# A change to a kernel

A Trainium2 kernel in raw Bass. Each change is traced through the code before it is run; then its result is given, and at the end why.

## The inputs

From the reference program:

~~~python
D_MODEL = 1024
BATCH = 1
SEQ = 512
DEPTH = 2
GRID_W = 64
CTX_LEN = 256
N_MIXERS = 2
N_ATTN_LAYERS = (DEPTH + 1) // 2
N_GLA_LAYERS = DEPTH // 2
ALPHA = (2.0 * DEPTH) ** 0.25
BETA = (8.0 * DEPTH) ** -0.25
LN_EPS = 1e-5
DIFF_HEADS = 8
DIFF_HEAD_DIM = D_MODEL // DIFF_HEADS // 2
Q_BLOCK = 128
ROPE_BASE = 10000.0
ROT_FREQS = DIFF_HEAD_DIM // 4
GLA_HEADS = 4
GLA_DK = D_MODEL // 2 // GLA_HEADS
GLA_DV = D_MODEL // GLA_HEADS
GLA_GATE_RANK = 16
GLA_TAU = 16.0
GLA_CHUNK = 64
N_EXPERTS = 16
N_GROUPS = 4
EXPERTS_PER_GROUP = N_EXPERTS // N_GROUPS
TOP_K = 2
D_EXPERT = D_MODEL // 2
MOE_BLOCK = 128
kernel_name = 'hybrid_diffattn_gla_grouped_moe_prefix'
_drawn_inputs = setup_inputs
def setup_inputs(seed: int = 0) -> dict:
    key = jax.random.key(seed)
    ks = jax.random.split(key, 24)
    def nrm(k, shape, scale):
        return jax.random.normal(k, shape, jnp.float32) * scale
    dk_tot = GLA_HEADS * GLA_DK
    dv_tot = GLA_HEADS * GLA_DV
    return {
        'x': nrm(ks[0], (BATCH, SEQ, D_MODEL), 1.0),
        'c': nrm(ks[1], (BATCH, D_MODEL), 1.0),
        'ctx': nrm(ks[2], (BATCH, CTX_LEN, D_MODEL), 1.0),
        'c_ctx': nrm(ks[3], (D_MODEL,), 1.0),
        'ada_w': nrm(ks[4], (DEPTH, D_MODEL, 6 * D_MODEL), D_MODEL ** -0.5),
        'ada_b': nrm(ks[5], (DEPTH, 6 * D_MODEL), 0.02),
        'ln_g': 1.0 + nrm(ks[6], (DEPTH, 2, D_MODEL), 0.02),
        'ln_b': nrm(ks[7], (DEPTH, 2, D_MODEL), 0.02),
        'attn_w_qkv': nrm(ks[8], (N_ATTN_LAYERS, D_MODEL, 3 * D_MODEL), D_MODEL ** -0.5),
        'attn_w_o': nrm(ks[9], (N_ATTN_LAYERS, D_MODEL, D_MODEL), BETA * D_MODEL ** -0.5),
        'attn_lambda': nrm(ks[10], (N_ATTN_LAYERS, 4, DIFF_HEAD_DIM), 0.1),
        'attn_subln_g': 1.0 + nrm(ks[11], (N_ATTN_LAYERS, 2 * DIFF_HEAD_DIM), 0.02),
        'gla_w_in': nrm(ks[12], (N_GLA_LAYERS, D_MODEL, 2 * dk_tot + 2 * dv_tot), D_MODEL ** -0.5),
        'gla_wg_down': nrm(ks[13], (N_GLA_LAYERS, 2, D_MODEL, GLA_GATE_RANK), D_MODEL ** -0.5),
        'gla_wg_up': nrm(ks[14], (N_GLA_LAYERS, 2, GLA_GATE_RANK, dk_tot), GLA_GATE_RANK ** -0.5),
        'gla_bg': nrm(ks[15], (N_GLA_LAYERS, 2, dk_tot), 0.1),
        'gla_norm_g': 1.0 + nrm(ks[16], (N_GLA_LAYERS, GLA_DV), 0.02),
        'gla_w_o': nrm(ks[17], (N_GLA_LAYERS, dv_tot, D_MODEL), BETA * dv_tot ** -0.5),
        'router_w': nrm(ks[18], (D_MODEL, N_EXPERTS), D_MODEL ** -0.5),
        'router_b': nrm(ks[19], (N_EXPERTS,), 0.01),
        'moe_w_gate': nrm(ks[20], (DEPTH, N_EXPERTS, D_MODEL, D_EXPERT), D_MODEL ** -0.5),
        'moe_w_up': nrm(ks[21], (DEPTH, N_EXPERTS, D_MODEL, D_EXPERT), D_MODEL ** -0.5),
        'moe_w_down': nrm(ks[22], (DEPTH, N_EXPERTS, D_EXPERT, D_MODEL), BETA * D_EXPERT ** -0.5),
    }
def setup_inputs(seed=0):
    import zlib
    import numpy as np
    out = dict(_drawn_inputs(seed))
    spreads = {}
    factors = {'attn_subln_g': 4.037, 'gla_bg': 2.956, 'gla_norm_g': 5.367}
    for name, (base, spread) in spreads.items():
        noise = np.random.default_rng([zlib.crc32(name.encode()), seed]).standard_normal(out[name].shape)
        drawn = base * np.exp(spread * noise) if base else spread * noise
        out[name] = jnp.asarray(drawn.astype(out[name].dtype))
    for name, factor in factors.items():
        out[name] = (out[name] * factor).astype(out[name].dtype)
    return out
~~~

## The kernel

This version passes the check below. Parts that the changes do not touch are left out, as marked.

~~~python
from contextlib import ExitStack
import math
import numpy as np
import concourse.bass as bass
from concourse import mybir
ALU = mybir.AluOpType
ACT = mybir.ActivationFunctionType
F32 = mybir.dt.float32
I32 = mybir.dt.int32
AX = mybir.AxisListType
P = 128
D = 1024
KC = D // P
SEQ, CTX = 512, 256
TOK = SEQ + CTX
LT, CT = SEQ // P, CTX // P
NT = LT + CT
ALPHA = 4.0 ** 0.25
EPS = 1e-5
HEADS, HD = 8, 64
# ... lines 21 to 36 left out
ROWC = 96
STREAM = [("ada", 0, j) for j in range(4)]
# ... lines 39 to 52 left out
ADA_ITEMS = [p for p, it in enumerate(STREAM) if it[0] == "ada"]
PLAIN = [*ADA_ITEMS[:4], 4, 5, 6, *ADA_ITEMS[4:12], 7, 8, 9, *ADA_ITEMS[12:]]
PLAIN += [GLA0 + j for j in (0, 1, 4, 2, 3, 5)]
ADA_PHASE = [0] * 4 + [1] * 8 + [2] * 12
ADA_FIRST = [0, 4, 12]
# ... lines 58 to 117 left out
def constants():
    ident = np.eye(P, dtype=np.float32)
# ... lines 120 to 135 left out
    cs = np.stack([np.cos(ang), np.sin(ang)], 1).astype(np.float32).reshape(P, 2 * SEQ)
# ... lines 137 to 151 left out
def build(nc, a, out, consts, dumps=None):
    dumps = dumps or {}
    stack = ExitStack()
    with stack:
        def sb(name, cols, dt=F32, parts=P):
            return stack.enter_context(nc.sbuf_tensor(name, [parts, cols], dt))
        def sem(name):
            return stack.enter_context(nc.semaphore(name))
# ... lines 160 to 163 left out
        cst = sb("cst", 4 * P + ROWC)
        cs = sb("cos_sin_or_masks", 8 * P)
# ... lines 166 to 169 left out
        bank = [banks[:, i * 512:(i + 1) * 512] for i in range(8)]
        score = [banks[:, i * 1536:(i + 1) * 1536] for i in range(2)]
        ident, rot, tri, ones = (cst[:, i * P:(i + 1) * P] for i in range(4))
# ... lines 173 to 175 left out
        modd = dram("mod_rows", [2, 2, 6 * D])
# ... lines 177 to 183 left out
        modc = [take(32) for _ in range(2)]
# ... lines 185 to 208 left out
        const_ld, x_ld, silu_c = sem("const_loaded"), sem("x_loaded"), sem("silu_c_done")
        ada_row = sem("ada_row_ready")
        adab_ld, ada_st = sem("ada_bias_loaded"), sem("ada_rows_stored")
        modc_ld = sem("mod_cols_loaded")
        xt_mm = sem("x_transposed")
        ht_l = sem("h_latent_ready")
        ht_c = sem("h_context_ready")
        S = {}
# ... lines 217 to 232 left out
        hT = A0[:, :].rearrange("p (c t) -> p c t", c=KC)
        xst = A1[:, :].rearrange("p (t n) -> p t n", t=NT)
# ... lines 235 to 238 left out
        PR = [A3[:, NT * 512 + i * 2 * TOK:NT * 512 + (i + 1) * 2 * TOK].rearrange("p (m k) -> p m k", m=2) for i in range(2)]
# ... lines 240 to 245 left out
        ADAT = [[A3[:, 1024:1536]], [half1[:, 0, :], half1[:, 1, :]], [A0[:, 4096 + i * 512:4608 + i * 512] for i in range(3)]]
        ADAB = [[A3[:, 1536:2048]], [half1[:, 2, :], half1[:, 3, :]], [A0[:, 2048 + i * 512:2560 + i * 512] for i in range(3)]]
# ... lines 248 to 267 left out
        DIAG = [A3[:, 4 * D + k * P:4 * D + (k + 1) * P] for k in range(2 * NT + 1)]
# ... lines 269 to 272 left out
        V1 = A1[:, :].rearrange("p (t n) -> p t n", t=NT)
        R1 = A2[:, 0:LT * D].rearrange("p (t n) -> p t n", t=LT)
        QK = A3[:, 0:4096].rearrange("p (h k t) -> p h k t", h=GH, k=2)
# ... lines 276 to 279 left out
        GB = [W[:, 0:2 * TOK].rearrange("p (d t) -> p d t", d=2) for W in (W0, W1)]
        LS = W0[:, 1536:3072].rearrange("p (d t) -> p d t", d=2)
        LVB = [x.rearrange("p (k t) -> p k t", k=2) for x in (W0[:, 3072:4096], W1[:, 1536:2560], W1[:, 2560:3584])]
        SD = [x.rearrange("p (b t) -> p b t", b=4) for x in (W1[:, 3584:4096], U[:, TOK + 512:TOK + 1024])]
        W2_ = slot(GLA0 + 10)
        TL = [x.rearrange("p (k t) -> p k t", k=4) for x in (A2[:, 4096:6144], W2_[:, 0:2048])]
        VARD = [W2_[:, 2048 + 768 * i:2816 + 768 * i].rearrange("p (k t) -> p k t", k=6) for i in range(2)]
        KXG = W2_[:, 3584:4096].rearrange("p (d t) -> p d t", d=2)
        HC = hT[:, :, SEQ:TOK]
        pair = lambda n: HC[:, n // 2, (n % 2) * P:(n % 2 + 1) * P]
        SO, VARO = [pair(n) for n in range(12)], [pair(12 + n) for n in range(4)]
        gdT = U[:, 0:TOK]
        wup = U[:, TOK:TOK + 512]
        wdn = U[:, TOK + 512:TOK + 1024].rearrange("p (c r) -> p c r", c=KC)
        cosT, sinT = cs[:, 0:SEQ], cs[:, SEQ:2 * SEQ]
        maskv = cs[:, :].rearrange("p (k t) -> p k t", k=8)
        def bcast_row(ap_1d, n):
            return ap_1d.unsqueeze(0).to_broadcast([P, n])
        def src_of(p):
            kind, l, j = STREAM[p]
# ... lines 300 to 307 left out
        def expert_load(eng, l, i, e, stream):
            q = MOEBASE[l] + 3 * stream + i
            if i < 2:
                src = a[("moe_w_up", "moe_w_gate")[i]][l].rearrange("e (p c) n -> p e (c n)", c=KC)
                src, dst = src[:, bass.ds(e, 1), :].rearrange("p e n -> p (e n)"), slot(q)
            else:
                src = a["moe_w_down"][l].rearrange("e (c p) n -> p e c n", c=4)
                src = src[:, bass.ds(e, 1), :, :].rearrange("p e c n -> p (e c) n")
                dst = slot(q).rearrange("p (c n) -> p c n", c=4)
            eng.dma_start(dst, src).then_inc(expert_ld[i] if stream else ring_ld[SLOT_OF[q]], 16)
        def expert_stream(eng, l, stream, passed):
            with eng.Fori(1, POS) as m:
                o = 28 * stream - 4
                e = eng.value_load(ldI[0:1, bass.ds(4 * m + o, 1)], min_val=2, max_val=NE - 1)
                for i, done in enumerate(("u_mm", "g_mm", "yd_mm")):
                    r = eng.value_load(ldI[0:1, bass.ds(4 * m + o + 1 + i, 1)], min_val=1, max_val=2 * MAXP[l])
                    eng.wait_ge(L[l][done], r)
                    eng.sem_inc(passed, 1)
                    expert_load(eng, l, i, e, stream)
        def used_value(p):
            return PLAIN.index(p) + 1
        vr_tiles = [(2, 4), (2, 5), (3, 4), (3, 5)] + [(j, t) for j in (4, 2, 3, 5) for t in range(LT)]
        vr_first = [[j for j, t in vr_tiles].index(j) for j in range(2, 6)]
        vr_last = [max(n for n in range(len(vr_tiles)) if vr_tiles[n][0] == j) for j in range(2, 6)]
        VR_CUT = [0, 2, 4, 6, 8, 9, 10, 11, 12]
# ... lines 333 to 338 stand in the diff
            for s in range(2):
                eng.dma_start(mvv[:, :, s, :], modd[l][s, 0:2 * D].rearrange("(v p c) -> p v c", v=2, c=KC)).then_inc(modc_ld, 16)
        def ffn_cols(eng, l):
            eng.wait_ge(ada_st, ADA_ROWS[1 + l])
            mvv = modf.rearrange("p (v s c) -> p v s c", v=2, s=2)
            for s in range(2):
                eng.dma_start(mvv[:, :, s, :], modd[l][s, 3 * D:5 * D].rearrange("(v p c) -> p v c", v=2, c=KC)).then_inc(S["modf_ld"], 16)
        def attn_units():
# ... lines 347 to 372 stand in the diff
                if kind == "moe":
                    i = j % 3
                    v = sp.value_load(finI[0:1, (0, 1, 2)[i]:(1, 2, 3)[i]], min_val=8, max_val=2 * MAXP[l] + 2)
                    sp.wait_ge(L[l][("u_mm", "g_mm", "yd_mm")[i]], v)
                    sp.sem_inc(S["passed"], 1)
                elif kind == "gap":
                    sp.wait_ge(S["go_mm"], 16)
                    sp.wait_ge(S["xres_ld"], 16 * (NT + LT))
# ... lines 381 to 385 left out
            def issue(p):
                if p >= RING:
                    free(p)
                sp.dma_start(slot(p), src_of(p) if STREAM[p][0] != "moe" else None).then_inc(ring_ld[SLOT_OF[p]], 16)
            for p in range(4):
                issue(p)
# ... lines 392 to 397 stand in the diff
                rows = (P, DV)[l] // KC
# ... lines 399 to 434 stand in the diff
                    sp.wait_ge(L[0]["tbl"], 1)
                    ffn_cols(sp, 1)
                    ln_columns(lnm, 1, 0)
                for p in range(GLA0, MOEBASE[1] if l else GLA0):
                    if p == GLA0 + 2:
                        sp.wait_ge(L[0]["pd_mm"], NT)
                    if STREAM[p][0] != "gap":
                        issue(p)
                    if p == GLA0:
                        sp.wait_ge(S["rope_done"], 16)
                        sp.wait_ge(S["yfill"], 32)
                        sp.dma_start(cs[:, :], consts[:, 4 * P + ROWC + 2 * SEQ:NCONST]).then_inc(S["mask_ld"], 16)
# ... lines 447 to 457 left out
            for q in range(len(STREAM) - RING, len(STREAM)):
                sp.wait_ge(ring_ld[SLOT_OF[q]], 16 * loads(q))
        @block.tensor
        def _(pe):
# ... lines 462 to 464 left out
            def ada(n, dst):
                p = ADA_ITEMS[n]
                w = slot(p).rearrange("p (c n) -> p c n", c=KC)
                ring_wait(p)
                for c in range(KC):
                    for q in range(4):
                        mm = pe.matmul(dst[32 * q:32 * q + 2, :], cw[:, c, :], w[:, c, q * P:(q + 1) * P],
# ... lines 472 to 485 stand in the diff
                    pe.wait_ge(S["ya_ld3"], 32)
                else:
                    pe.wait_ge(L[l][f"ya_ld{t % 3}"], after(l, f"ya_ld{t % 3}", 32 * (t // 3 + 1)))
            def weigh(t):
                fetched(0, t)
# ... lines 491 to 494 left out
                for h in range(2):
                    for k in range(2):
                        mm = pe.matmul(bank[4 + 2 * (t % 2) + h][:, :], DIAG[k * NT + t], yab[0][2 * (t % 3) + k][:, h * 512:(h + 1) * 512],
                                       start=(k == 0), stop=(k == 1))
                mm.then_inc(L[0]["pd_mm"], 1)
            def turn_x(t):
# ... lines 501 to 503 left out
                b = bank[0:2] if t in (0, 2) else bank[2:4]
                for c in range(KC):
                    mm = pe.transpose(b[c // 4][:, (c % 4) * P:(c % 4 + 1) * P],
                                      X[0][:, t, :].rearrange("p (q c) -> p c q", c=KC)[:, c, :], ident)
                mm.then_inc(S["t2_mm"], 1)
# ... lines 509 to 523 stand in the diff
                if hg:
                    pe.wait_ge(S["o_ev"], NT * 4 * hg)
                    pe.wait_ge(ada_row, 12)
                def rotate(i):
                    pe.wait_ge(S["qraw"], i + 1)
                    if i >= 2:
                        pe.wait_ge(S["rope_done"], i - 1)
                    pe.matmul(bank[4 + i % 2][:, :], rot, qraw[i % 2], start=True, stop=True).then_inc(S["rot_mm"], 1)
                for part in range(2):
                    p = base + part
                    ring_wait(p)
                    w = slot(p).rearrange("p (c n) -> p c n", c=KC)
                    for hb in range(4):
                        i = 8 * hg + 4 * part + hb
                        if i >= 2:
# ... lines 539 to 546 stand in the diff
                        mm.then_inc(S["proj_mm"], 1)
                        if i % 8:
                            rotate(i - 1)
                    pe.wait_ge(S["proj_mm"], 8 * hg + 4 * part + 4)
                    pe.sem_inc(ring_used, 1)
                rotate(8 * hg + 7)
# ... lines 553 to 555 left out
                for t in range(NT):
                    n = NT * hg + t
                    if t >= 2:
                        pe.wait_ge(S["v_ev"], n - 1)
                    for c in range(KC):
                        mm = pe.matmul(bank[6 + t % 2][:, :], hT[:, c, t * P:(t + 1) * P], w[:, c, :],
                                       start=(c == 0), stop=(c == KC - 1))
                    mm.then_inc(S["v_mm"], 1)
                pe.wait_ge(S["v_mm"], NT * (hg + 1))
# ... lines 565 to 569 left out
                pe.wait_ge(S["v_ev"], NT * (hg + 1))
                def scores(k):
# ... lines 572 to 576 left out
                    if k - 2 in ADA_UNITS[hg]:
                        pe.wait_ge(ada_row, ADA_UNITS[hg][k - 2][-1] + 1)
                    q = [qT[64 * m:64 * m + 64, hb, t * P:(t + 1) * P] for m in range(2)]
                    kl = [kT[64 * m:64 * m + 64, hb, 0:SEQ] for m in range(2)]
                    kc = [kT[64 * m:64 * m + 64, hb, SEQ:TOK] for m in range(2)]
                    if t < LT:
                        pe.matmul(b1[:, 0:CTX], q[0], kc[0], start=True, stop=True).then_inc(S["sc_half"], 1)
                        pe.matmul(b0[:, :], q[0], kl[0], start=True, stop=True)
                        pe.matmul(b2[:, :], q[1], kT[64:128, hb, CTX:TOK], start=True, stop=True)
                        pe.wait_ge(S["sc_half"], LT * (u // NT) + t + 1)
                        mm = pe.matmul(b1[:, CTX:2 * CTX], q[1], kl[1][:, 0:CTX], start=True, stop=True)
                    else:
                        pe.matmul(b0[:, 0:CTX], q[0], kc[0], start=True, stop=True)
                        mm = pe.matmul(b1[:, 0:CTX], q[1], kc[1], start=True, stop=True)
                    mm.then_inc(S["sc_mm"], 1)
                def turn_probs(k):
# ... lines 593 to 595 left out
                    if t < LT:
                        if u >= 1:
                            pe.wait_ge(S["at_ev_lo"], u)
                        for kb in range(4):
                            mm = pe.transpose(bank[6][:, kb * P:(kb + 1) * P], PR[k % 2][:, 0, kb * P:(kb + 1) * P], ident)
# ... lines 601 to 605 left out
                    for kb in (4, 5):
                        mm = pe.transpose(bank[7][:, (kb - 4) * P:(kb - 3) * P], PR[k % 2][:, 0, kb * P:(kb + 1) * P], ident)
                    mm.then_inc(S["at_mm"], 1)
                def av(k):
# ... lines 610 to 613 left out
                    blocks = list(range(NT)) if t < LT else [4, 5]
# ... lines 615 to 620 left out
                for k in range(len(units) + 1):
                    if k + 2 < len(units):
                        scores(k + 2)
                        for i, n in enumerate(ADA_UNITS[hg].get(k + 2, ())):
# ... lines 625 to 629 left out
            def mixer_out(l):
# ... lines 631 to 634 left out
                src = [oall, R1][l]
# ... lines 636 to 640 left out
                def turn_o(t):
# ... lines 642 to 646 left out
                    turn(src[:, t, :]).then_inc(E["turn_mm"], 1)
# ... lines 648 to 757 left out
            pe.wait_ge(ada_row, 24)
# ... lines 759 to 796 left out
            def level(h, k):
# ... lines 798 to 802 left out
                src = QK[:, h] if k == 0 else LVB[(7 * h + k - 1) % 3]
# ... lines 804 to 861 left out
            for i in range(8):
                part, h = divmod(i, 4)
                p = GLA0 + part
                if i == 4:
                    pe.wait_ge(S["h2"], NT)
                    pe.wait_ge(S["gw_ld"], 96)
                    pe.wait_ge(S["wz"], 1)
                    for c in range(KC):
                        pe.matmul(bank[4][0:64, :], wdn[:, c, :], hT[:, c, 0:SEQ], start=(c == 0), stop=(c == KC - 1))
                    for c in range(KC):
                        mm = pe.matmul(bank[5][0:64, 0:CTX], wdn[:, c, :], hT[:, c, SEQ:TOK], start=(c == 0), stop=(c == KC - 1))
# ... lines 873 to 878 left out
                for c in range(KC):
                    mm = pe.matmul(bank[i % 2][:, :], w[:, c, h * P:(h + 1) * P], hT[:, c, 0:SEQ], start=(c == 0), stop=(c == KC - 1))
# ... lines 881 to 883 left out
                if part:
                    if h >= 2:
                        pe.wait_ge(S["gk_ev"], h - 1)
                    for c in range(KC):
                        mm = pe.matmul(bank[2 + i % 2][:, 0:CTX], w[:, c, h * P:(h + 1) * P], hT[:, c, SEQ:TOK],
# ... lines 889 to 941 left out
                mm.then_inc(L[1]["pd_mm"], 1)
        @block.scalar
        def _(act):
            cnt = [0]
            def link(ins):
# ... lines 947 to 964 stand in the diff
                    act.wait_ge(ada_st, ADA_ROWS[1])
                for i in range(8 * hg, 8 * hg + 8):
                    hb, dst = i % 4, (qT, kT)[(i % 8) // 4]
                    act.wait_ge(S["proj_mm"], i + 1)
                    if i >= 2:
                        act.wait_ge(S["rot_mm"], i - 1)
                        act.wait_ge(S["rope_cos"], i - 1)
                    scale = -float(HD) ** -0.5 if i % 8 < 4 else 1.0
                    act.activation(qraw[i % 2], bank[i % 2][:, :], ACT.Copy, scale=scale).then_inc(S["qraw"], 1)
                    act.activation(dst[:, hb, SEQ:TOK], bank[2 + i % 2][:, 0:CTX], ACT.Copy, scale=scale).then_inc(S["ctx_ev"], 1)
                for t in range(NT):
                    act.wait_ge(S["v_mm"], NT * hg + t + 1)
                    act.activation(vA[:, t, :], bank[6 + t % 2][:, :], ACT.Copy).then_inc(S["v_ev"], 1)
                units = attn_units()
                def probs(k):
# ... lines 980 to 987 left out
                    for m in range(2):
                        if t < LT:
                            src, dst = score[k % 2][:, m * TOK:(m + 1) * TOK], PR[k % 2][:, m, :]
                        else:
                            src, dst = bank[3 * (k % 2) + m][:, 0:CTX], PR[k % 2][:, m, SEQ:TOK]
                        ins = act.activation(dst, src, ACT.Exp, bias=st[:, 4 + m:5 + m], scale=-1.0, accum_out=st[:, 6 + m:7 + m])
                    ins.then_inc(S["exped"], 1)
                def out(k):
# ... lines 996 to 1001 left out
                    act.activation(aT[k % 2][:, 4:6, :], bank[7][:, 0:2 * P].rearrange("p (k q) -> p k q", k=2), ACT.Copy
                                   ).then_inc(S["at_ev_hi"], 1)
                def fin(k):
# ... lines 1005 to 1009 left out
                    act.activation(oall[:, t, h * P:(h + 1) * P], bank[7][:, 256:384], ACT.Copy, scale=st[:, 12:13]
# ... lines 1011 to 1033 left out
            act.wait_ge(S["init"], 1)
            act.activation(rstd, ss, ACT.Sqrt, bias=epst, scale=1.0 / P).then_inc(S["rms_sqrt"], 1)
            def mixer_out(l):
                E = L[l]
                n = TILES[l]
                def turned_o(t):
# ... lines 1040 to 1044 left out
                    for c in range(KC):
                        ins = act.activation(oT[t % 2][:, c, :], bank[2 + c // 4][:, (c % 4) * P:(c % 4 + 1) * P], ACT.Copy,
                                             scale=gcol[l][:, c:c + 1])
# ... lines 1048 to 1055 left out
                def normal(t):
                    x, r, s = X[l][:, t, :], rs[:, t:t + 1], ns[:, t:t + 1]
                    act.wait_ge(E["bn"], after(l, "bn", t + 1))
                    act.activation(r, mv[:, 1:2], ACT.Sqrt, bias=epst).then_inc(E["ln_sqrt"], 1)
# ... lines 1060 to 1062 left out
                    act.activation(HF[l][t], x, ACT.Identity, bias=s, scale=r).then_inc(E["ln_n"], 1)
# ... lines 1064 to 1067 left out
                    act.activation(x, x, ACT.Identity, bias=s, scale=r).then_inc(E["ln_n2"], 1)
# ... lines 1069 to 1078 left out
            def moe(l):
# ... lines 1080 to 1082 left out
                def turned(j):
                    act.wait_ge(E["xt"], j + 1)
                    act.activation(xT[:, 4:8, :], bank[1][:, :].rearrange("p (c t) -> p c t", c=4), ACT.Copy).then_inc(E["xt_a"], 1)
                act.sem_inc(E["y_a"], 1)
                act.wait_ge(S["yfill"], 32)
                act.dma_start(pad[(PADB - 1) * P:, 0:P], ident).then_inc(E["y_st"], 16)
# ... lines 1089 to 1092 left out
                with act.Fori(0, MAXP[l]) as j:
                    with act.If(j + 1 < nb):
# ... lines 1095 to 1101 left out
                        if l == 0:
                            act.activation(ysb[:, 0:512], bank[5][:, :], ACT.Copy).then_inc(E["y_a"], 1)
# ... lines 1104 to 1109 left out
                def normal(t):
# ... lines 1111 to 1113 left out
                    act.activation(sd[:, 1:2], mv[:, 1:2], ACT.Sqrt, bias=epst).then_inc(E["ln2_sqrt"], 1)
                    act.wait_ge(E["ln2_r"], after(l, "ln2_r", t + 1))
                    if l == 0:
                        x = X[0][:, t, :]
                        act.activation(x, x, ACT.Identity, bias=nmu[:, 1:2], scale=sd[:, 1:2]).then_inc(E["ln2_n"], 1)
# ... lines 1119 to 1133 left out
            def modulated(t):
                s = 0 if t < LT else 1
                mvv = modc[1].rearrange("p (v s c) -> p v s c", v=2, s=2)
# ... lines 1137 to 1140 left out
                for c in range(KC):
                    ins = act.activation(hT[:, c, t * P:(t + 1) * P], b[c // 4][:, (c % 4) * P:(c % 4 + 1) * P], ACT.Identity,
                                         bias=mvv[:, 0, s, c:c + 1], scale=mvv[:, 1, s, c:c + 1])
# ... lines 1144 to 1147 left out
            def log_sigmoid(h, part):
# ... lines 1149 to 1156 left out
                else:
                    link(act.activation(LS[:, :, :], LS[:, :, :], ACT.Exp, scale=-1.0))
                    act.activation(LS[:, :, :], LS[:, :, :], ACT.Ln, bias=1.0).then_inc(S["ls_exp"], 1)
            for i in range(8):
                part, h = divmod(i, 4)
                if i == 4:
                    act.wait_ge(S["gd_mm"], 1)
                    act.activation(gdT[0:64, 0:SEQ], bank[4][0:64, :], ACT.Copy)
                    act.activation(gdT[0:64, SEQ:TOK], bank[5][0:64, 0:CTX], ACT.Copy).then_inc(S["gd_ev"], 1)
# ... lines 1166 to 1170 left out
                if part:
                    act.wait_ge(S["gk_mm"], h + 1)
                    act.activation(KX[:, h, :], bank[2 + i % 2][:, 0:CTX], ACT.Copy).then_inc(S["gk_ev"], 1)
# ... lines 1174 to 1176 left out
            def project(n):
# ... lines 1178 to 1181 left out
                dst = (V1 if j < 4 else R1)[:, t, (j % 2) * 512:(j % 2 + 1) * 512]
                act.activation(dst, vr_bank[n][:, :], ACT.Copy if j < 4 else ACT.Silu).then_inc(S["gv_ev"], 1)
            def level(h, k):
                n = 7 * h + k
                act.wait_ge(S["lv_arg"], n + 1)
                act.activation(LVB[n % 3], LVB[n % 3], ACT.Exp, scale=inv).then_inc(S["lv_exp"], 1)
            bias = lambda n: bstot[:, n:n + 1]
            def decay_context(h):
# ... lines 1190 to 1196 left out
                act.activation(KXG[:, 1, :], bb[:, SEQ:TOK], ACT.Exp, scale=-inv, bias=bias(ctot[h % 2] + 1)).then_inc(S["kc_exp"], 1)
            def decay_blocks(h):
# ... lines 1199 to 1203 left out
                act.activation(tl[:, 0, :], bf[:, 0:SEQ], ACT.Exp, scale=inv)
                act.activation(tl[:, 2, :], bb[:, 0:SEQ], ACT.Exp, scale=inv)
                for b in range(4):
                    act.activation(tl[:, 1, b * P:(b + 1) * P], bf[:, b * P:(b + 1) * P], ACT.Exp, scale=-inv, bias=bias(b))
                    act.activation(tl[:, 3, b * P:(b + 1) * P], bb[:, b * P:(b + 1) * P], ACT.Exp, scale=-inv, bias=bias(4 + b))
# ... lines 1209 to 1211 left out
            def off_diagonal(h, g):
# ... lines 1213 to 1215 left out
                act.activation(HC[:, 2 * g:2 * g + 2, :], bank[6 + g % 2][:, :].rearrange("p (c t) -> p c t", c=2), ACT.Copy
                               ).then_inc(S["off_ev"], 1)
            def context_keys(h):
                act.wait_ge(S["kc_mm"], h + 1)
                act.activation(KXT[:, :, :, :], bank[7][:, :].rearrange("p (d t e) -> p d t e", d=2, t=2), ACT.Copy
                               ).then_inc(S["kc_ev"], 1)
            def context_states(h):
                act.wait_ge(S["st_mm"], h + 1)
                act.activation(ST[:, :, :], bank[6][:, :].rearrange("p (d e) -> p d e", d=2), ACT.Copy).then_inc(S["st_ev"], 1)
# ... lines 1225 to 1266 left out
            act.activation(rstd[:, 0:16], ss[:, 0:16], ACT.Sqrt, bias=epst, scale=1.0 / DV).then_inc(S["rms_sqrt"], 1)
# ... lines 1268 to 1270 left out
        def _(v):
# ... lines 1272 to 1276 left out
            def ada(n, src):
                j = STREAM[ADA_ITEMS[n]][2]
                ph = ADA_PHASE[n]
                m = n - ADA_FIRST[ph]
                cols = slice((m % 4) * P, (m % 4 + 1) * P)
                if m == 0:
# ... lines 1283 to 1297 stand in the diff
            v.wait_ge(S["lam_ld"], 16)
            v.wait_ge(ada_row, 4)
            lv4 = lamv.rearrange("p (k d) -> p k d", k=4)
            for i in range(2):
                ins = v.tensor_tensor_reduce(out=Z[:, i * HD:(i + 1) * HD], in0=lv4[:, 2 * i, :], in1=lv4[:, 2 * i + 1, :], scale=1.0, scalar=0.0,
                                             op0=ALU.mult, op1=ALU.add, accum_out=lam4[:, i:i + 1])
            ins.then_inc(S["lam_a"], 1)
# ... lines 1305 to 1311 stand in the diff
                    hb, dst = i % 4, (qT, kT)[(i % 8) // 4]
                    v.wait_ge(S["rot_mm"], i + 1)
                    v.wait_ge(S["rope_cos"], i + 1)
                    if i:
                        v.wait_ge(S["rope_done"], i)
                    link(v.tensor_tensor(rtmp, bank[4 + i % 2][:, :], sinT, ALU.mult))
                    v.tensor_tensor(dst[:, hb, 0:SEQ], dst[:, hb, 0:SEQ], rtmp, ALU.add).then_inc(S["rope_done"], 1)
                units = attn_units()
                def maxes(k):
# ... lines 1321 to 1326 left out
                    src = score[k % 2].rearrange("p (m k) -> p m k", m=2)
                    if t >= LT:
                        src = score[k % 2][:, 0:2 * SEQ].rearrange("p (m k) -> p m k", m=2)[:, :, 0:CTX]
                    v.tensor_reduce(st[:, 4:6], src, AX.X, ALU.min).then_inc(S["maxed"], 1)
                def mix(k):
# ... lines 1332 to 1338 left out
                    v.scalar_tensor_tensor(PR[k % 2][:, 0, lo:TOK], PR[k % 2][:, 1, lo:TOK], st[:, 14:15],
                                           PR[k % 2][:, 0, lo:TOK], ALU.mult, ALU.add).then_inc(S["pmix"], 1)
# ... lines 1341 to 1353 left out
                for k in range(len(units)):
                    items = ADA_UNITS[hg].get(k + 1, ())
                    for i, n in enumerate(items):
                        v.wait_ge(ring_used, used_value(ADA_ITEMS[items[-1]]))
# ... lines 1358 to 1363 left out
            def rms_rows(l):
                nh, w = (HEADS, P) if l == 0 else (GH, DV)
                n = TILES[l]
                src = [oall, R1][l]
                v.wait_ge(S["rms_sqrt"], l + 1)
                link(v.reciprocal(rstd[:, 0:n * nh], rstd[:, 0:n * nh]))
                for t in range(n):
                    o = src[:, t, :].rearrange("p (h w) -> p h w", h=nh)
                    r = rstd[:, t * nh:(t + 1) * nh].unsqueeze(2).to_broadcast([P, nh, w])
# ... lines 1373 to 1382 left out
            def router_rows(l):
                sh, sc = (modf[:, k * 16:(k + 1) * 16].rearrange("p (s c) -> p s c", s=2) for k in range(2))
                g, b = (lnm[:, k * KC:(k + 1) * KC].unsqueeze(1).to_broadcast([P, 2, KC]) for k in range(2))
# ... lines 1386 to 1392 left out
                for k, col in enumerate((sc[:, 0, :], sh[:, 0, :], sc[:, 1, :], sh[:, 1, :])):
                    ins = v.tensor_tensor(rwm[:, :, k, :], rwt, col.unsqueeze(2).to_broadcast([P, KC, 16]), ALU.mult)
                ins.then_inc(L[l]["rw_rdy"], 1)
            def mixer_norm(l):
# ... lines 1397 to 1402 left out
                for t in range(n):
                    x = X[l][:, t, :]
                    if t == 0:
                        v.wait_ge(S["xres_ld"], 16 * (NT + (LT if l else 0)))
# ... lines 1407 to 1555 left out
            def moe(l):
# ... lines 1557 to 1570 left out
                if l == 0:
                    v.wait_ge(S["lnc_ld"], LNC)
                    v.wait_ge(modc_ld, 64)
# ... lines 1574 to 1641 left out
            def log_sigmoid(h, d):
# ... lines 1643 to 1648 left out
                for o, w in [(b * P, P) for b in range(4)] + [(SEQ, CTX)]:
                    src, dst = LS[:, d, o:o + w], gb[:, d, o:o + w]
                    if d:
                        src, dst = src[:, ::-1], dst[:, ::-1]
# ... lines 1653 to 1677 left out
            def diag(h, k):
                i = 8 * h + k
                v.wait_ge(S["lv_mm"], i + 1)
                ps = bank[4 + i % 2][:, :].rearrange("p (b t) -> p b t", b=4)
                mk = maskv[:, k, :].unsqueeze(1).to_broadcast([P, 4, P])
                if k == 0:
                    if h >= 2:
                        v.wait_ge(S["go_mm"], 4 * (h - 1))
                    v.tensor_tensor(SD[h % 2], ps, mk, ALU.mult).then_inc(S["lv_ev"], 1)
                else:
                    v.wait_ge(S["lv_ev"], i)
                    v.copy_predicated(SD[h % 2], mk.bitcast(I32), ps).then_inc(S["lv_ev"], 1)
# ... lines 1690 to 1694 left out
            def decay_blocks(h):
# ... lines 1696 to 1703 left out
                for n, src in enumerate((kf[:, 0, :], qf[:, 3, :], kb[:, 3, :], qb[:, 0, :],
                                         qf[:, 1, :], qf[:, 2, :], qf[:, 3, :], qb[:, 0, :], qb[:, 1, :], qb[:, 2, :])):
                    dst = VARO[n] if n < 4 else VARD[h % 2][:, n - 4, :]
# ... lines 1707 to 1749 left out
        def _(g):
# ... lines 1751 to 1755 left out
            g.dma_start(lamv, a["attn_lambda"][0].rearrange("k d -> (k d)").unsqueeze(0).to_broadcast([P, 4 * HD])).then_inc(S["lam_ld"], 16)
            def fill(l):
                w = slice(l * PADB // 2 * P, (l + 1) * PADB // 2 * P)
                g.dma_start(pad[w, :].rearrange("(b p) n -> p b n", p=P),
                            cs[:, :].unsqueeze(1).to_broadcast([P, PADB // 2, D])).then_inc(S["yfill"], 16)
            g.wait_ge(S["cs_ld"], 16)
            for i in range(16):
                hb, dst = i % 4, (qT, kT)[(i % 8) // 4]
# ... lines 1764 to 1767 left out
                g.tensor_tensor(dst[:, hb, 0:SEQ], qraw[i % 2], cosT, ALU.mult).then_inc(S["rope_cos"], 1)
                if i == 7:
                    g.wait_ge(S["v_mm"], NT)
# ... lines 1771 to 1776 left out
            def mixer_rows(l):
# ... lines 1778 to 1780 left out
                for t in range(n):
                    src = xsave[t * P:(t + 1) * P, :] if l else (
                        a["x"][0][t * P:(t + 1) * P, :] if t < LT else a["ctx"][0][(t - LT) * P:(t - LT + 1) * P, :])
                    g.dma_start(X[l][:, t, :], src).then_inc(S["xres_ld"], 16)
                if l == 0:
                    g.wait_ge(ada_st, ADA_ROWS[1])
# ... lines 1787 to 1790 left out
                if l == 0:
                    g.wait_ge(ada_st, ADA_ROWS[2])
# ... lines 1793 to 1833 left out
            def moe(l):
# ... lines 1835 to 1866 left out
                if l == 0:
# ... lines 1868 to 1872 left out
                    g.wait_ge(E["bn2"], NT)
# ... lines 1874 to 1939 left out
~~~

## The check

Each version is built for the chip and then run in the instruction-level simulator with its race detector on. The run must end, and the outputs must be finite and agree with the reference within bounds. A version can fail by a data race, a semaphore race, a deadlock, NaN or inf, wrong values, a read of memory that it has not written, or a refusal by the build. The simulator fills memory that was never written with NaN and refuses most reads of bytes that still belong to an earlier tile.

## Change 1, to the kernel above

~~~diff
--- before.py
+++ after.py
@@ -333,6 +333,23 @@
         VR_AT = {(h, k): 8 + 4 * h + i for h in (1, 2) for i, k in enumerate((0, 4, 5, 6))}
         vr_bank = [bank[2 + n % 2] if n < 4 else bank[6 + n % 2] if n < 8 else bank[3] for n in range(len(vr_tiles))]
         gate_bank = [bank[5:8]] + [bank[0:3]] * (GH - 1)
+        def rows_of(ph, i, q):
+            l, j = STREAM[ADA_ITEMS[ADA_FIRST[ph] + 4 * i]][1:]
+            return l, slice(j, j + 4), slice(32 * q, 32 * q + 2)
+        def load_bias(eng, ph):
+            for i, tile in enumerate(ADAB[ph]):
+                for q in range(4):
+                    l, js, ps = rows_of(ph, i, q)
+                    src = a["ada_b"][l].rearrange("(j q n) -> q j n", q=4, n=P)[q, js, :]
+                    eng.dma_start(tile[ps, :].rearrange("p (j n) -> p j n", j=4), src.unsqueeze(0).to_broadcast([2, 4, P])
+                                 ).then_inc(adab_ld, 16)
+        def store_rows(eng, ph):
+            eng.wait_ge(ada_row, (4, 12, 24)[ph])
+            for i, tile in enumerate(ADAT[ph]):
+                for q in range(4):
+                    l, js, ps = rows_of(ph, i, q)
+                    dst = modd[l].rearrange("s (j q n) -> q s j n", q=4, n=P)[q, :, js, :]
+                    eng.dma_start(dst, tile[ps, :].rearrange("p (j n) -> p j n", j=4)).then_inc(ada_st, 16)
         def mod_cols(eng, l, n):
             eng.wait_ge(ada_st, ADA_ROWS[n])
             mvv = modc[l].rearrange("p (v s c) -> p v s c", v=2, s=2)
@@ -347,26 +364,9 @@
             return [(hb, t) for hb in range(4) for t in (0, 1, 4, 2, 3, 5)]
         @block.sync
         def _(sp):
-            sp.dma_start(cst[:, :], consts[:, 0:4 * P + ROWC]).then_inc(const_ld, 16)
             sp.dma_start(c_raw[:, 0:8], a["c"][0].rearrange("(p c) -> p c", c=KC)).then_inc(const_ld, 16)
             sp.dma_start(c_raw[:, 8:16], a["c_ctx"].rearrange("(p c) -> p c", c=KC)).then_inc(const_ld, 16)
-            def rows_of(ph, i, q):
-                l, j = STREAM[ADA_ITEMS[ADA_FIRST[ph] + 4 * i]][1:]
-                return l, slice(j, j + 4), slice(32 * q, 32 * q + 2)
-            def load_bias(ph):
-                for i, tile in enumerate(ADAB[ph]):
-                    for q in range(4):
-                        l, js, ps = rows_of(ph, i, q)
-                        src = a["ada_b"][l].rearrange("(j q n) -> q j n", q=4, n=P)[q, js, :]
-                        sp.dma_start(tile[ps, :].rearrange("p (j n) -> p j n", j=4), src.unsqueeze(0).to_broadcast([2, 4, P])
-                                     ).then_inc(adab_ld, 16)
-            def store_rows(ph):
-                sp.wait_ge(ada_row, (4, 12, 24)[ph])
-                for i, tile in enumerate(ADAT[ph]):
-                    for q in range(4):
-                        l, js, ps = rows_of(ph, i, q)
-                        dst = modd[l].rearrange("s (j q n) -> q s j n", q=4, n=P)[q, :, js, :]
-                        sp.dma_start(dst, tile[ps, :].rearrange("p (j n) -> p j n", j=4)).then_inc(ada_st, 16)
+            sp.dma_start(cst[:, :], consts[:, 0:4 * P + ROWC]).then_inc(const_ld, 16)
             def free(p):
                 q = before(p)
                 kind, l, j = STREAM[q]
@@ -392,6 +392,10 @@
             def ln_columns(dst, l, k):
                 for i, name in enumerate(("ln_g", "ln_b")):
                     sp.dma_start(dst[:, i * KC:(i + 1) * KC], a[name][l, k].rearrange("(p c) -> p c", c=KC)).then_inc(S["lnc_ld"], 16)
+            issue(4)
+            sp.dma_start(cs[:, :], consts[:, 4 * P + ROWC:4 * P + ROWC + 2 * SEQ]).then_inc(S["cs_ld"], 16)
+            for p in range(5, 10):
+                issue(p)
             ln_columns(lnc, 0, 1)
             ln_columns(lnm, 0, 0)
             for l, name in enumerate(("attn_subln_g", "gla_norm_g")):
@@ -399,36 +403,24 @@
                 for r in range(P // rows):
                     sp.dma_start(gcol[l][r * rows:(r + 1) * rows, :], a[name][0].rearrange("(p c) -> p c", c=KC)).then_inc(S["lnc_ld"], 16)
             sp.dma_start(rb, a["router_b"].unsqueeze(0).to_broadcast([P, 16])).then_inc(S["lnc_ld"], 16)
-            sp.wait_ge(S["init"], 2)
-            load_bias(0)
-            for t in range(NT):
-                src = a["x"][0][t * P:(t + 1) * P, :] if t < LT else a["ctx"][0][(t - LT) * P:(t - LT + 1) * P, :]
-                sp.dma_start(xst[:, t, :], src).then_inc(x_ld, 16)
-            issue(4)
-            store_rows(0)
-            mod_cols(sp, 0, 0)
-            sp.dma_start(cs[:, :], consts[:, 4 * P + ROWC:4 * P + ROWC + 2 * SEQ]).then_inc(S["cs_ld"], 16)
-            issue(5)
-            for p in range(6, 10):
-                issue(p)
-            sp.wait_ge(xt_mm, KC)
-            load_bias(1)
+            sp.wait_ge(xt_mm, NT)
+            load_bias(sp, 1)
             for n in range(4, 15):
                 issue(ADA_ITEMS[n])
-            store_rows(1)
+            store_rows(sp, 1)
             ffn_cols(sp, 0)
             issue(ADA_ITEMS[15])
             for p, it in enumerate(STREAM):
                 if it[:2] == ("wo", 0):
                     issue(p)
             sp.wait_ge(S["v_mm"], 2 * NT)
-            load_bias(2)
+            load_bias(sp, 2)
             for n in range(16, 24):
                 issue(ADA_ITEMS[n])
             for i in (0, 1, 2):
                 free(MOE0 + i)
                 expert_load(sp, 0, i, 0, 0)
-            store_rows(2)
+            store_rows(sp, 2)
             mod_cols(sp, 1, 2)
             for l in range(2):
                 if l:
@@ -472,14 +464,13 @@
                                        start=(c == 0), stop=(c == KC - 1))
                 mm.then_inc(ring_used, 1)
             def transpose_x():
-                for c in range(KC):
-                    if c >= 3:
-                        pe.wait_ge(ht_l, c - 2)
-                        pe.wait_ge(ht_c, c - 2)
-                    for t in range(NT):
-                        b = bank[c % 3] if t < LT else bank[3 + c % 3]
-                        o = (t % LT) * P
-                        mm = pe.transpose(b[:, o:o + P], xst[:, t, :].rearrange("p (q c) -> p c q", c=KC)[:, c, :], ident)
+                for t in range(NT):
+                    if t >= 3:
+                        pe.wait_ge(ht_l, t - 2)
+                        pe.wait_ge(ht_c, t - 2)
+                    for c in range(KC):
+                        mm = pe.transpose(bank[2 * (t % 3) + c // 4][:, (c % 4) * P:(c % 4 + 1) * P],
+                                          xst[:, t, :].rearrange("p (q c) -> p c q", c=KC)[:, c, :], ident)
                     mm.then_inc(xt_mm, 1)
             def fetched(l, t):
                 if l and t == 3:
@@ -509,15 +500,13 @@
             pe.wait_ge(const_ld, 48)
             for i in range(2):
                 pe.transpose(bank[6 + i][:, 0:P], ident, ident)
+            pe.wait_ge(x_ld, 16 * NT)
+            transpose_x()
             pe.wait_ge(silu_c, 1)
             for n in range(4):
                 if n >= 2:
                     pe.wait_ge(ada_row, n - 1)
                 ada(n, bank[6 + n % 2][:, 0:P])
-            pe.wait_ge(x_ld, 16 * NT)
-            transpose_x()
-            pe.wait_ge(ht_l, KC)
-            pe.wait_ge(ht_c, KC)
             k_blk = 0
             for hg in range(2):
                 base = 4 + 3 * hg
@@ -539,8 +528,12 @@
                             pe.wait_ge(S["qraw"], i - 1)
                             pe.wait_ge(S["ctx_ev"], i - 1)
                         for c in range(KC):
+                            if i == 0:
+                                pe.wait_ge(ht_l, NT + c + 1)
                             pe.matmul(bank[i % 2][:, :], w[:, c, hb * P:(hb + 1) * P], hT[:, c, 0:SEQ],
                                       start=(c == 0), stop=(c == KC - 1))
+                        if i == 0:
+                            pe.wait_ge(ht_c, NT + KC)
                         for c in range(KC):
                             mm = pe.matmul(bank[2 + i % 2][:, 0:CTX], w[:, c, hb * P:(hb + 1) * P], hT[:, c, SEQ:TOK],
                                            start=(c == 0), stop=(c == KC - 1))
@@ -947,18 +940,28 @@
                 cnt[0] += 1
                 ins.then_inc(S["act"], 1)
                 act.wait_ge(S["act"], cnt[0])
+            for t in range(NT):
+                src = a["x"][0][t * P:(t + 1) * P, :] if t < LT else a["ctx"][0][(t - LT) * P:(t - LT + 1) * P, :]
+                act.dma_start(xst[:, t, :], src).then_inc(x_ld, 16)
+            act.wait_ge(S["init"], 2)
+            load_bias(act, 0)
             act.wait_ge(const_ld, 48)
             act.activation(c_act, c_raw, ACT.Silu).then_inc(silu_c, 1)
-            def context_h(l):
-                act.wait_ge(modc_ld, 16 * 2)
-                mvv = modc[l].rearrange("p (v s c) -> p v s c", v=2, s=2)
-                for c in range(KC):
-                    act.wait_ge(xt_mm, c + 1)
-                    act.activation(hT[:, c, SEQ:TOK], bank[3 + c % 3][:, 0:CTX], ACT.Identity,
-                                   bias=mvv[:, 0, 1, c:c + 1], scale=mvv[:, 1, 1, c:c + 1]).then_inc(ht_c, 1)
+            for t in range(NT):
+                act.wait_ge(xt_mm, t + 1)
+                act.activation(hT[:, 4:8, t * P:(t + 1) * P], bank[2 * (t % 3) + 1][:, :].rearrange("p (c q) -> p c q", c=4), ACT.Copy
+                               ).then_inc(ht_c, 1)
+            store_rows(act, 0)
             act.wait_ge(S["lam_a"], 1)
             act.activation(lam4[:, 2:4], lam4[:, 0:2], ACT.Exp).then_inc(S["lam_b"], 1)
-            context_h(0)
+            mod_cols(act, 0, 0)
+            act.wait_ge(modc_ld, 16 * 2)
+            act.wait_ge(ht_l, NT)
+            act.wait_ge(ht_c, NT)
+            for c in range(KC):
+                mvv = modc[0].rearrange("p (v s c) -> p v s c", v=2, s=2)
+                x = hT[:, c, SEQ:TOK]
+                act.activation(x, x, ACT.Identity, bias=mvv[:, 0, 1, c:c + 1], scale=mvv[:, 1, 1, c:c + 1]).then_inc(ht_c, 1)
             for hg in range(2):
                 if hg:
                     act.wait_ge(S["o_mm"], NT * 4 * hg)
@@ -1283,15 +1286,19 @@
                     v.wait_ge(adab_ld, ADA_ROWS[ph])
                 one = 1.0 if j in (2, 3, 8, 9) else 0.0
                 v.scalar_tensor_tensor(ADAT[ph][m // 4][:, cols], src, one, ADAB[ph][m // 4][:, cols], ALU.add, ALU.add).then_inc(ada_row, 1)
-            def latent_h(l):
+            def latent_h():
                 v.wait_ge(modc_ld, 16 * 2)
-                mvv = modc[l].rearrange("p (v s c) -> p v s c", v=2, s=2)
+                v.wait_ge(ht_c, NT)
+                v.wait_ge(ht_l, NT)
+                mvv = modc[0].rearrange("p (v s c) -> p v s c", v=2, s=2)
                 for c in range(KC):
-                    v.wait_ge(xt_mm, c + 1)
-                    v.tensor_scalar(hT[:, c, 0:SEQ], bank[c % 3][:, :], mvv[:, 1, 0, c:c + 1], mvv[:, 0, 0, c:c + 1],
-                                    ALU.mult, ALU.add).then_inc(ht_l, 1)
+                    x = hT[:, c, 0:SEQ]
+                    v.tensor_scalar(x, x, mvv[:, 1, 0, c:c + 1], mvv[:, 0, 0, c:c + 1], ALU.mult, ALU.add).then_inc(ht_l, 1)
             v.memset(epst, EPS).then_inc(S["init"], 1)
             v.memset(ADAB[0][0], 0.0).then_inc(S["init"], 1)
+            for t in range(NT):
+                v.wait_ge(xt_mm, t + 1)
+                v.tensor_copy(hT[:, 0:4, t * P:(t + 1) * P], bank[2 * (t % 3)][:, :].rearrange("p (c q) -> p c q", c=4)).then_inc(ht_l, 1)
             for n in range(4):
                 v.wait_ge(ring_used, used_value(ADA_ITEMS[n]))
                 ada(n, bank[6 + n % 2][:, 0:P])
@@ -1305,7 +1312,7 @@
             v.wait_ge(S["lam_b"], 1)
             link(v.tensor_tensor(nlam, lam4[:, 3:4], lam4[:, 2:3], ALU.subtract))
             link(v.tensor_scalar(nlam, nlam, -LAMBDA0, None, ALU.add))
-            latent_h(0)
+            latent_h()
             v.wait_ge(S["cs_ld"], 16)
             for hg in range(2):
                 for i in range(8 * hg, 8 * hg + 8):
~~~

### Trace

1. The hunks in order.
- Build scope: `rows_of`, `load_bias(eng, ph)` and `store_rows(eng, ph)` move out of the sync block and take the engine. Buffers are ADAB, ADAT and `modd`; semaphores are `adab_ld`, `ada_row` and `ada_st`.
- Sync start: `cst` is loaded after the two `c_raw` loads (`const_ld`).
- Sync: `issue(4)`, the `cs` load and `issue(5..9)` come before the small loads.
- Sync: the `init` wait, `load_bias(0)`, the x loads, `store_rows(0)` and `mod_cols(sp, 0, 0)` leave. `xt_mm` is waited to NT = 6 instead of KC = 8.
- Tensor: `transpose_x` is token-major in banks 0 to 5 and runs before the four `ada` calls. The waits on `ht_l` and `ht_c` move into projection i = 0.
- Scalar: x loads, `load_bias(act, 0)`, raw copies to `hT[:, 4:8]`, `store_rows(act, 0)`, `mod_cols(act, 0, 0)` and in-place modulation of context columns.
- Vector: raw copies to `hT[:, 0:4]`, then `latent_h` in place on latent columns.

2. Names and counts. `load_bias` uses `a`, ADAB, `rows_of` and `adab_ld`, all in the enclosing scope before any block. `const_ld` still receives 3 × 16 = 48, and both PE and ACT wait for 48, so their order is free. `x_ld` receives 6 × 16 = 96, and PE waits for `16 * NT` = 96.

3. Transpose layout. Trip t = 0 writes bank 0 (c 0..3) and bank 1 (c 4..7); t = 1 uses banks 2 and 3; t = 2 uses 4 and 5; t = 3 returns to 0 and 1. At t = 3 PE waits for `ht_l` ≥ 1 and `ht_c` ≥ 1. Those are the copies of t = 0, from bank 0 on Vector and bank 1 on Scalar. At t = 5 it waits for 3 and 3, the copies of t = 2 from banks 4 and 5. No bank is written while read, and Vector reads only even banks while Scalar reads only odd ones. The Trainium skill's PSUM page makes any two engines on one bank and quadrant a collision; here none meet.

4. Values. The input view `"p (q c) -> p c q"` at c gives partition q and column token, as before. Bank column `(c % 4) * P` unpacks as `"p (c q) -> p c q", c=4` into `hT[:, 0:4, ...]` or `hT[:, 4:8, ...]`, both [128, 4, 128]. The tokens t = 0..3 fill 0:512 and t = 4, 5 fill 512:768. The modulation then uses the same scale and bias columns: s = 0 for latent, s = 1 for context. The fp32 copy between changes nothing. PSUM reads by Scalar and Vector with SBUF fp32 outputs are legal.

5. Does in-place modulation race with the raw copies? Scalar writes chunks 4..7 and Vector 0..3 for all tokens, whereas `latent_h` touches all chunks of 0:512. Vector first waits for `ht_c` ≥ 6 and `ht_l` ≥ 6. Scalar likewise waits for both at 6 before touching 512:768. Each semaphore has one incrementing engine, in order, so 6 means the six copies. The two modulations are on disjoint columns. Source and destination coincide exactly, so the shifted-overlap hazard of the two-port mode is absent.

6. First projection. With i = 0, c = 0, PE waits for `ht_l` ≥ 7; at c = 7 for 14 = NT + KC, the final count. Then `ht_c` ≥ 14 precedes the context matmuls. The matmuls write banks 0 and 2, whose reader was Vector, finished before count 7. Projection i = 1 writes banks 1 and 3, whose Scalar reads precede `ht_c` = 14. Banks 4 and 5 are first used in `rotate`, later still. All later projections follow on PE.

7. Banks 6 and 7: `ada` writes them after the identity transposes filled all 128 partitions, so Vector's full read remains defined. `ada(2)` still waits for `ada_row` ≥ 1.

8. Is there a cycle at the start? Scalar issues x, waits for `init` 2 (two Vector memsets), then `const_ld`, then copies. Vector copies next. PE needs only `const_ld`, `x_ld` and those copies, then `silu_c`, already given. Vector adds four rows, then does lambda and signals `lam_a`. Scalar's `store_rows` needs `ada_row` 4, then `lam_a`, gives `lam_b`, then does `mod_cols`. Vector passes `lam_b` before waiting for `modc_ld`. No wait points backward.

9. Can `adab_ld` ≥ 64 be met by phase 1's loads? Phase 0 has 4 DMAs = 64, now on the ACT queue; phase 1 has 8 on the SP queue. `xt_mm` ≥ 6 alone shows only that Scalar issued phase 0, since `ht_c` follows the issue, and the DMA page says issue is no completion. Before the change `store_rows(0)` on SP waited for `ada_row` 4. The remaining order must come from `issue(5..9)`.

10. Those issues call `free(p)` once p ≥ RING. A slot has 8 × 512 fp32 columns = 16 KiB. A0, A1, A2 and A3 reach at least 6144 columns each, 24 KiB, so 96 KiB together. With about 208 KiB usable, at most 112 KiB remain: seven slots even before `cs`, `cst` and U are counted, and six after. For a ring filled in order with six slots, `issue(9)` replaces item 3 and needs its use, `used_value(3)` = 4; with seven it needs item 2, value 3. The plain branch of `free` and `before` are among the omitted lines, but a wait on `ring_used` is their evident role. `ring_used` ≥ 3 means `ada(2)` completed, which waited for `ada_row` ≥ 1, and Vector produced that only after `adab_ld` ≥ 64. Thus phase 1's bias loads come after phase 0's wait has passed. With five slots the wait is stronger, on the first projection. The suspicion closes through the ring, subject to those omitted lines.

11. Does that ring wait hang with five slots? `issue(9)` would need projection part 0. It needs modulated hT, which Scalar and Vector now prepare with ACT-issued stores and loads, and item 4, already issued. `cs` is issued before. It completes.

12. `ada_st`: phase 0 gives 64 from ACT. SP's `store_rows(1)` waits for `ada_row` 12, whose extra rows follow the attention projections, which follow modulation, which follows Scalar's `ada_st` wait. No mixing occurs. `modc_ld` reaches 32 by ACT; the second pair is issued after `ada_row` 24, so the waits for 32 are long past.

13. Buffers. `ADAB[0]` is memset before `init` 2 and loaded after Scalar waits for it. `ADAT[0]` in A3 is read by ACT's stores, which Scalar waits out before modulating; later A3 users come after. `ADAB[1]` in `half1` is loaded after `xt_mm` = 6, the last transpose, so xst is no longer read. Extra early occupancy: hT is now written before lambda's scratch `Z`. Where `Z` lies is left out, so no fault is shown.

14. Weighing: banks, values and start order close on printed lines. The riskiest change is `adab_ld` fed by two queues, closed by PE's `pe.wait_ge(ada_row, n - 1)` through the ring release in `issue(5..9)`. An unseen alias of `Z` is the remaining doubt. The forecast is a pass.

Verdict before the run: it passes the check (chance of passing: 79 in 100).

### Result

The version passed the check. It also gave the right result on a Trainium2 chip.

## Why change 1 passed

A near version failed with a data race:

~~~text
RaceCondition: Single-core race (core 0)
READ(arena0) without proper synchronization with prior op WRITE(arena0) which is Activation instruction #16, but this READ is only synchronized with Activation instructions through #14.
Prior Instruction I-4510 : ACT Activation wait:S[x_transposed]>=5 out=[dt.float32@arena0_set+3584:[[6144, 128], [768, 4], [1, 128]]] in=[dt.float32@banks_set+1536:[[4096, 128], [1, 512]], 0, 1, 0] func=ActivationFunctionType.Copy  update:S[h_context_ready]++1
[cut]
~~~

From that version to this one:

~~~diff
--- before.py
+++ after.py
@@ -958,4 +958,5 @@
             act.wait_ge(modc_ld, 16 * 2)
             act.wait_ge(ht_l, NT)
+            act.wait_ge(ht_c, NT)
             for c in range(KC):
                 mvv = modc[0].rearrange("p (v s c) -> p v s c", v=2, s=2)
@@ -1289,4 +1290,5 @@
                 v.wait_ge(modc_ld, 16 * 2)
                 v.wait_ge(ht_c, NT)
+                v.wait_ge(ht_l, NT)
                 mvv = modc[0].rearrange("p (v s c) -> p v s c", v=2, s=2)
                 for c in range(KC):
~~~

The riskiest place is a queue reading its own earlier writes. Scalar copies the raw transposes into `hT[:, 4:8, ...]`, then modulates `hT[:, c, SEQ:TOK]` in place. `act.wait_ge(ht_c, NT)` makes it wait for its own six copies; without it `ht_l` ≥ 6 is the only wait on the copies left there, beside the `modc_ld` wait for the columns.

The near version's message fits that. The prior write waits for `x_transposed` ≥ 5, so it is the copy of t = 4. Its offset 3584 = 4·768 + 512 is chunk 4, token 512. The message does not name the reader; it is likely Scalar's modulation at c = 4. Its "through #14" likely follows from `ht_l` ≥ 6, which needs the sixth transpose, for which PE waited for `ht_c` ≥ 3, the copy of t = 2. The copies of t = 3, 4 and 5 stay uncovered.

Vector also waits for `ht_c` and rereads chunks 0 to 3 that it wrote itself, but before that it had already waited for `ada_row` ≥ 4, which its own instructions after the copies raise. This version adds `v.wait_ge(ht_l, NT)`; no message shows a race there.

The rule is in the message, and in the Bass notes: same-engine waits are often required. The Trainium skill's VectorE page measured stale same-engine reads on trn2, one with a ScalarE accumulator output. The near version on a chip: not run.

The trace in hindsight. The forecast was right. Step 5 decided it: both engines wait for `ht_c` ≥ 6 and `ht_l` ≥ 6 before modulating in place; the near version lacked, on each engine, the wait for its own semaphore. Step 14 ranked `adab_ld` as the riskiest change instead and did not single out the own-engine waits. Step 10 rested on the omitted body of `free` and `before` and on a bound for the ring size; the `adab_ld` count also relies on the omitted `ADA_ROWS`. Step 13 left the place of `Z` open. The simulator pass settles both doubts for the checker, and the chip gave the right result.

To carry over. When a one-pass PSUM evacuation becomes a copy followed by an in-place update, check that each engine has a wait or an explicit drain that covers its own copies, as well as a wait that covers the other engine's, before it rereads the tile.
